# A change to a kernel

A Trainium2 kernel in Tile. Each change is traced through the code before it is run; then its result is given, and at the end why.

## The inputs

From the reference program:

~~~python
D_MODEL = 1024
BATCH = 1
SEQ = 256
DEPTH = 2
DEC_BATCH = 8
DEC_SEQ = 8
PAST_LEN = 2048
PAGE_SIZE = 128
EPS = 1e-6
FFN_DIM = 2816
RET_HEADS = 4
RET_DK = 128
RET_DV = 256
RET_QK_W = RET_HEADS * RET_DK
RET_V_W = RET_HEADS * RET_DV
RET_CHUNK = 128
ROPE_BASE = 10000.0
S5_GROUP = 16
S5_WIDTH = D_MODEL
S5_GROUPS = S5_WIDTH // S5_GROUP
S5_STATE = 64
SSD_INNER = 2 * D_MODEL
SSD_HEADDIM = 64
SSD_HEADS = SSD_INNER // SSD_HEADDIM
SSD_GROUPS = 4
SSD_HPG = SSD_HEADS // SSD_GROUPS
SSD_STATE = 128
SSD_CONV = 4
SSD_CHUNK = 128
SSD_CONV_DIM = SSD_INNER + 2 * SSD_GROUPS * SSD_STATE
N_BRANCH = 3
IN_SPLITS = (RET_QK_W, RET_QK_W, RET_V_W, RET_V_W, S5_WIDTH, SSD_INNER, SSD_CONV_DIM, SSD_HEADS, N_BRANCH * D_MODEL)
IN_DIM = sum(IN_SPLITS)
IN_OFFSETS = tuple(int(o) for o in np.cumsum(IN_SPLITS)[:-1])
kernel_name = "hybrid_retention_s5_ssd_gated_step"
_first_inputs = setup_inputs
_narrow_inputs = setup_inputs
~~~

The reference program's inputs, by name, type and shape:

~~~text
x_prompt: float32 [1, 256, 1024]
x_sample: float32 [8, 8, 1024]
state_ret: float32 [2, 8, 4, 128, 256]
state_s5: float32 [2, 8, 64, 64, 2]
state_ssm: float32 [2, 8, 32, 64, 128]
state_conv: float32 [2, 8, 3, 3072]
ffn1_norm: float32 [2, 1024]
ffn1_w_gu: float32 [2, 1024, 5632]
ffn1_w_down: float32 [2, 2816, 1024]
mix_norm: float32 [2, 1024]
w_in: float32 [2, 1024, 12320]
ret_ln_g: float32 [2, 1024]
ret_w_o: float32 [2, 1024, 1024]
s5_a_re: float32 [2, 64, 64]
s5_a_im: float32 [2, 64, 64]
s5_log_dt: float32 [2, 64]
s5_b_re: float32 [2, 64, 64, 16]
s5_b_im: float32 [2, 64, 64, 16]
s5_c_re: float32 [2, 64, 16, 64]
s5_c_im: float32 [2, 64, 16, 64]
s5_d: float32 [2, 1024]
s5_w_glu: float32 [2, 1024, 2048]
ssd_conv_w: float32 [2, 4, 3072]
ssd_conv_b: float32 [2, 3072]
ssd_dt_bias: float32 [2, 32]
ssd_a_log: float32 [2, 32]
ssd_d: float32 [2, 32]
ssd_norm: float32 [2, 2048]
ssd_w_o: float32 [2, 2048, 1024]
w_out: float32 [2, 1024, 1024]
ffn2_norm: float32 [2, 1024]
ffn2_w_gu: float32 [2, 1024, 5632]
ffn2_w_down: float32 [2, 2816, 1024]
final_norm: float32 [1024]
~~~

## The kernel

This version passes the check below. Parts that the changes do not touch are left out, as marked.

~~~python
from contextlib import ExitStack
import math
import numpy as np
import concourse.bass as bass
import concourse.tile as tile
from concourse import mybir
F32 = mybir.dt.float32
F32R = mybir.dt.float32r
I32 = mybir.dt.int32
AF = mybir.ActivationFunctionType
ALU = mybir.AluOpType
PSUM = bass.MemoryType.PSUM
DRAM = bass.MemoryType.DRAM
D = 1024
KD = 8
LP = 256
NB = 8
LS = 8
NS = NB * LS
T = LP + NS
# ... lines 21 to 24 left out
RH = 4
# ... lines 26 to 29 left out
CH = 1024
CK = 4
NC = LP // CK
NK = T // CK
# ... lines 34 to 37 left out
FIRST = 1000
FK = 3
FX = 40
DTL = 3
URAW = 6
NPRI = 200
AHEAD = 120
# ... lines 45 to 53 stand in the diff
    t8 = np.arange(NS) % LS
# ... lines 55 to 66 stand in the diff
            pick[32 * b + t, 8 * b + t] = 1
    put("pick", pick)
    put("eye16", np.tile(np.eye(16, dtype=f), (8, 1)))
# ... lines 70 to 76 stand in the diff
    k1[:, 0] = 0
    put("kmask", k1)
    sg = np.where(np.arange(128) < 64, 1.0, -1.0)[:, None]
    put("tps", (sg * TWO_PI).astype(f))
    lay = np.zeros((2, 2, NS, 2, 128), f)
    for q, hl, js in ((0, 0, (0, 2)), (0, 1, (1,)), (1, 0, (0, 1)), (1, 1, (2,))):
        for b in range(NB):
# ... lines 84 to 92 stand in the diff
        o += v.shape[1]
    return np.ascontiguousarray(np.concatenate(list(parts.values()), 1)), off
def build_tabs():
    f = np.float32
    half = 64
    inv = (10000.0 ** (-np.arange(half, dtype=f) / f(half))).astype(f)
    pos = np.concatenate([np.arange(LP), np.tile(PAST + np.arange(LS), NB)]).astype(f)
    ang = (pos[None, :] * inv[:, None]).astype(f).astype(np.float64)
    cos, sin = np.cos(ang), np.sin(ang)
    tabs = np.zeros((128, 8, T))
    tabs[:, 0] = np.concatenate([cos, cos], 0)
    tabs[:, 1] = np.concatenate([-sin, sin], 0)
    lg = np.log1p(-np.exp2(-5.0 - np.arange(RH)))
    d0 = np.arange(LP)[None, :] - np.arange(128)[:, None]
    ds = np.arange(NS)[None, :] - np.arange(NS)[:, None]
# ... lines 108 to 114 stand in the diff
    sc[:, LP::LS] = 0
    tabs[:, 7] = sc
    return tabs.astype(f)
CONSTS, COFF = build_consts()
TABS = build_tabs()
COLS, _o = {}, 0
for _n, _w in (("ffn1_norm", 8), ("mix_norm", 8), ("ffn2_norm", 8), ("ret_ln_g", 8), ("s5_dg", 16), ("ssd_norm", 16),
# ... lines 122 to 125 left out
def _view(t, shape):
    n = 1
    for d in shape:
        n *= d
    t = t[:, :n]
    if len(shape) == 1:
        return t
    names = "abcd"[:len(shape)]
    return t.rearrange(f"p ({' '.join(names)}) -> p {' '.join(names)}", **dict(zip(names, shape)))
class Trunk:
    def __init__(self, tc, ap, depth, es):
        self.tc, self.nc, self.ap, self.depth = tc, tc.nc, ap, depth
        self.uid = 0
        P = lambda n, b, **kw: es.enter_context(tc.tile_pool(name=n, bufs=b, **kw))
        self.cp = P("consts", 1)
        self.wr = P("wraw", 3)
        self.wh = P("whi", 2)
        self.wl = P("wlo", 2)
# ... lines 144 to 150 stand in the diff
        self.dr = P("dr", 1, space=DRAM)
    def soon(self):
        return self.tc.high_priority(offset=SOON)
    def nm(self, s):
        self.uid += 1
        return f"{s}_{self.uid}"
    def t(self, dt=F32):
        return self.tp.tile([128, T], dt, tag="t", name=self.nm("t"))
    def tv(self, *shape, dt=F32):
        return _view(self.t(dt), shape)
    def A(self, *shape, dt=F32):
        return _view(self.pA.tile([128, 1152], dt, tag="A", name=self.nm("A")), shape)
    def B(self, *shape, dt=F32):
# ... lines 164 to 169 stand in the diff
        return t
    def s(self, tag, shape, dt=F32, bufs=None, pool=None):
        return (pool or self.sm).tile(list(shape), dt, tag=tag, name=self.nm(tag), bufs=bufs)
    def ps(self):
        return self.pb.tile([128, 512], F32, tag="b", name=self.nm("pb"))
    def pps(self):
        return self.pp.tile([128, 512], F32, tag="p", name=self.nm("pp"))
    def setup(self):
        nc, ap = self.nc, self.ap
        self.X = []
        for k in range(KD):
# ... lines 181 to 183 left out
            self.X.append(x)
        self.cols = [self.cp.tile([128, ap["cols"].shape[2]], F32, name=f"cols{l}") for l in range(self.depth)]
        nc.gpsimd.dma_start(out=self.cols[0], in_=ap["cols"][0])
        self.C = {}
        o0 = COFF["lay"][0]
        cb = self.cp.tile([128, o0], F32, name="cb")
        nc.gpsimd.dma_start(out=cb, in_=ap["consts"][:, :o0])
        self.C = {k: cb[:, o:o + w] for k, (o, w) in COFF.items() if o < o0}
        ones = self.cp.tile([128, 3, 128], F32, name="ones")
# ... lines 193 to 196 left out
        for n in (D, 512):
            o32 = self.cp.tile([128, 32], F32, name=f"ones32_{n}")
            nc.vector.memset(o32, 32.0 / n)
            self.ones32[n] = o32
        self.toep = self.dr.tile([128, G5 // 2, 128], F32, name="toep")
    def setup_mix(self):
        nc, ap = self.nc, self.ap
        for l in range(1, self.depth):
            nc.gpsimd.dma_start(out=self.cols[l], in_=ap["cols"][l])
        o0 = COFF["lay"][0]
        exact = self.cp.tile([128, CONSTS.shape[1] - o0], F32R, name="exact")
        for k, (o, w) in COFF.items():
            if o >= o0:
                raw = self.A(w)
# ... lines 211 to 221 stand in the diff
        yield
    def col(self, l, name, i):
        o = COLS[name][0] + i
        return self.cols[l][:, o:o + 1]
    def stream(self, name, l, width=128):
        nc = self.nc
        src = self.ap[name][l]
        n = src.shape[1]
        def gen():
            for c in range(0, n, CH):
                w = min(CH, n - c)
                raw = self.s("wraw", [128, CH], pool=self.wr)
                hi = self.s("whi", [128, CH], F32R, pool=self.wh)
                lo = self.s("wlo", [128, CH], F32R, pool=self.wl)
                with self.tc.high_priority(offset=AHEAD):
                    nc.sync.dma_start(out=raw[:, :w], in_=src[:, c:c + w])
                    nc.scalar.activation(hi[:, :w], raw[:, :w], AF.Copy)
                    nc.vector.tensor_tensor(lo[:, :w], raw[:, :w], hi[:, :w].bitcast(F32), op=ALU.subtract)
                for b in range(0, w, width):
                    yield hi[:, b:b + width], lo[:, b:b + width]
        return gen()
    def proj(self, st, xs, p=None):
# ... lines 244 to 246 left out
        n = len(xs)
        for k, (xh, xl) in enumerate(xs):
            wh, wl = next(st)
            nc.tensor.matmul(p[:, :T], wh, xh, start=k == 0, stop=False)
            nc.tensor.matmul(p[:, :T], wh, xl, start=False, stop=False)
            nc.tensor.matmul(p[:, :T], wl, xh, start=False, stop=k == n - 1)
        return p
    def split(self, src, hi=None):
        nc = self.nc
        hi = self.t(F32R)
        lo = self.t(F32R)
        nc.scalar.activation(hi, src, AF.Copy)
        nc.vector.tensor_tensor(lo, src, hi.bitcast(F32), op=ALU.subtract)
        return hi, lo
    ROWS = ((0, 0, 128), (128, 0, 128), (192, 64, 64))
    def rstd(self, tiles, n, then=None):
        nc = self.nc
        V = nc.vector
        pm = self.ps()
# ... lines 266 to 269 left out
        for i, x in enumerate(tiles):
# ... lines 271 to 274 left out
            if four:
                o = 32 * (i % 4)
                nc.tensor.matmul(pm[o:o + 32, :T], self.ones32[n], q, start=i < 4, stop=i >= len(tiles) - 4,
                                 tile_position=(0, o))
            else:
                qs.append(q)
        if four:
            q = self.t()
            nc.scalar.activation(q, pm[:, :T], AF.Copy)
            qs.append(q)
# ... lines 285 to 291 left out
        V.tensor_tensor(q, y, y, op=ALU.mult)
        V.tensor_tensor(h, v, q, op=ALU.mult)
        V.scalar_tensor_tensor(h, h, -10.0 / 3, h, op0=ALU.add, op1=ALU.mult)
        V.scalar_tensor_tensor(y, h, 5.0, y, op0=ALU.add, op1=ALU.mult)
        V.scalar_tensor_tensor(q, y, 0.140625, y, op0=ALU.mult, op1=ALU.mult)
        V.tensor_tensor(h, v, q, op=ALU.mult)
        V.tensor_scalar(h, h, -0.1875, 0.5625, op0=ALU.mult, op1=ALU.add)
        V.tensor_tensor(y, y, h, op=ALU.mult)
        pr = self.ps()
        for b, (_, o, m) in enumerate(self.ROWS):
            nc.tensor.matmul(pr[:, 128 * b:128 * b + m], y[:, b:b + 1].to_broadcast([128, 128]), self.C["ident"][:, o:o + m],
                             start=True, stop=True)
        r = self.t()
        nc.scalar.activation(r, pr[:, :T], AF.Copy)
        return r
    def scaled(self, l, name):
        nc = self.nc
        out = []
        def pair(k):
            g = self.col(l, name, k)
            hi = self.t(F32R)
            lo = self.t(F32R)
            nc.scalar.activation(hi, self.X[k], AF.Copy, scale=g)
            nc.vector.scalar_tensor_tensor(lo, self.X[k], g, hi.bitcast(F32), op0=ALU.mult, op1=ALU.subtract)
            out.append((hi, lo))
        with self.tc.high_priority(offset=NPRI):
            return out, self.rstd(self.X, D, pair)
    def norm(self, l, name, r):
        nc = self.nc
        hs = []
        for k in range(KD):
            h = self.t()
            nc.vector.scalar_tensor_tensor(h, self.X[k], self.col(l, name, k), r, op0=ALU.mult, op1=ALU.mult)
            hs.append(self.split(h))
# ... lines 326 to 336 left out
    def ffn(self, l, which, *sides, xd=None):
        nc = self.nc
        V = nc.vector
# ... lines 340 to 343 left out
        def gate(i):
            p = self.proj(st, h)
            hid[i] = self.t()
            V.tensor_tensor(hid[i], p[:, :T], r, op=ALU.mult)
            nc.scalar.activation(hid[i], hid[i], AF.Silu)
            V.tensor_tensor(hid[i], hid[i], r, op=ALU.mult)
        def up(i):
            p = self.proj(st, h)
            V.tensor_tensor(hid[i], hid[i], p[:, :T], op=ALU.mult)
            hid[i] = self.split(hid[i])
        def down(m, half):
            p = self.proj(sd, hid[half * KF // 2:(half + 1) * KF // 2])
            V.scalar_tensor_tensor(self.X[m], p[:, :T], 0.5, self.X[m], op0=ALU.mult, op1=ALU.add)
# ... lines 357 to 359 left out
        for half in range(2):
            main += [lambda i=i, f=f: f(i) for i in range(half * KF // 2, (half + 1) * KF // 2) for f in (gate, up)]
            main += [lambda m=m, half=half: down(m, half) for m in range(KD)]
        self.weave(main, *sides)
    DT_STEPS = 5
    def ssd_dt(self, l, h, r):
        nc, C = self.nc, self.C
        p = self.proj(self.stream("w_dt", l), h)
        y = self.t()
        nc.vector.tensor_tensor(y, p[:, :T], r, op=ALU.mult)
# ... lines 370 to 373 left out
        nc.scalar.activation(e, e, AF.Exp)
# ... lines 375 to 384 left out
        nc.vector.scalar_tensor_tensor(q, q, 1.0, z, op0=ALU.add, op1=ALU.mult)
        dt = self.t()
        nc.vector.scalar_tensor_tensor(dt, q, 2.0, y, op0=ALU.mult, op1=ALU.add)
        ea = self.s("ea", [128, 1])
        nc.scalar.activation(ea, self.col(l, "a_log", 0), AF.Exp)
        dta = self.t()
# ... lines 391 to 396 stand in the diff
                                cv[:, :, 127:128].to_broadcast([128, 2, 128]), op=ALU.subtract)
        sv = cum[:, LP:].rearrange("p (b t) -> p b t", b=NB)
        nc.vector.tensor_tensor(nrev[:, LP:].rearrange("p (b t) -> p b t", b=NB), sv,
                                sv[:, :, LS - 1:LS].to_broadcast([128, NB, LS]), op=ALU.subtract)
        w = self.t()
        nc.scalar.activation(w[:, :128], nrev[:, :128], AF.Exp, scale=-1.0, bias=cum[:, LP - 1:LP])
        nc.scalar.activation(w[:, 128:], nrev[:, 128:], AF.Exp, scale=-1.0)
        nc.vector.tensor_tensor(w, w, dt, op=ALU.mult)
        smk = C["smk"]
        nc.vector.tensor_scalar(dt, dt, smk[:, 0:1], None, op0=ALU.mult)
        for i, x in ((1, cum), (2, nrev), (3, w)):
            nc.vector.scalar_tensor_tensor(dt, x, smk[:, i:i + 1], dt, op0=ALU.mult, op1=ALU.add)
        yield
# ... lines 410 to 436 stand in the diff
        pc = self.ps()
        for hf in range(2):
# ... lines 439 to 445 stand in the diff
        p = self.proj(st, h)
        W = 3 + LP + NB * 11
        xp = self.s("xpad", [128, W], bufs=3)
        xs = xp[:, 3 + LP:].rearrange("p (b t) -> p b t", b=NB)
        nc.gpsimd.memset(xp[:, 0:3], 0.0)
        nc.gpsimd.tensor_copy(xs[:, :, 0:3], self.cst[:, j].rearrange("p (b r) -> p b r", b=NB))
        pv, xv = p[:, LP:T].rearrange("p (b t) -> p b t", b=NB), xs[:, :, 3:]
        with self.soon():
            if r is None:
                nc.scalar.activation(xp[:, 3:3 + LP], p[:, :LP], AF.Copy)
                nc.scalar.activation(xv, pv, AF.Copy)
            else:
                nc.vector.tensor_tensor(xp[:, 3:3 + LP], p[:, :LP], r[:, :LP], op=ALU.mult)
                nc.vector.tensor_tensor(xv, pv, r[:, LP:].rearrange("p (b t) -> p b t", b=NB), op=ALU.mult)
        nc.gpsimd.tensor_copy(self.cso[:, j, 0:3], xp[:, LP:LP + 3])
        nc.gpsimd.tensor_copy(self.cso[:, j, 3:].rearrange("p (b r) -> p b r", b=NB), xs[:, :, 8:11])
        n = W - 3
        acc = self.s("acc", [128, W], bufs=2)
        nc.scalar.activation(acc[:, :n], xp[:, :n], AF.Identity, scale=self.col(l, "conv_w", 4 * i),
                             bias=self.col(l, "conv_b", i))
# ... lines 466 to 469 left out
        nc.scalar.activation(out[:, :LP], acc[:, :LP], AF.Silu)
        nc.scalar.activation(out[:, LP:].rearrange("p (b t) -> p b t", b=NB),
                             acc[:, 3 + LP:].rearrange("p (b t) -> p b t", b=NB)[:, :, :LS], AF.Silu)
        return out
    def ssd_in(self, l, h, st, g, out, hs=None, r=None):
        nc, ap = self.nc, self.ap
        def unit(j):
# ... lines 477 to 480 left out
            if hs is not None and j < NRAW:
                out.append(self.conv(l, hs, st, XBC[6 * g + j], j, r))
            else:
                out.append(self.conv(l, h(), st, XBC[6 * g + j], j))
# ... lines 485 to 487 left out
    def ssd_part(self, q, st, ys, merged):
        nc = self.nc
        def unit(m):
            p = self.proj(st, ys[q])
            with self.soon():
                if q == 0:
                    a = self.t()
                    nc.scalar.activation(a, p[:, :T], AF.Copy)
                    merged.append(a)
# ... lines 497 to 508 stand in the diff
        n = hl.shape[1]
        for hf in range(2):
            p = self.ps()
            nc.tensor.matmul(p[:, :n], self.C["lay"][:, (2 * q + hf) * 128:(2 * q + hf + 1) * 128], hl, start=True, stop=True)
            nc.scalar.activation(out[:, hf], p[:, :n], AF.Copy)
    SSD_STEPS = 18
# ... lines 515 to 521 stand in the diff
            nc.gpsimd.dma_start(out=h0[i], in_=ap["ssm_in"][l][:, g, 2 * i:2 * i + 2])
# ... lines 523 to 595 stand in the diff
            po = self.ps()
            for b in range(4):
                nc.tensor.matmul(po[32 * b:32 * b + 32, :], cpd[:, 4 * hf + b], h0[2 * hf + b // 2][:, b % 2], start=True,
                                 stop=True)
            yo = yos[hf] = self.S(512)
            f = ec[:, hf, 32 * g:32 * g + 8].unsqueeze(2).to_broadcast([128, 8, 64])
            V.tensor_tensor(yo.rearrange("p (r c) -> p r c", r=8), po.rearrange("p (r c) -> p r c", r=8), f, op=ALU.mult)
        def update(i):
            for b in (2 * i, 2 * i + 1):
                hb = h0[i][:, b % 2]
# ... lines 606 to 613 stand in the diff
            pst = self.ps()
            for b in range(2):
                nc.tensor.matmul(pst, bt[:, b * 128:(b + 1) * 128], xw[:, b], start=b == 0, stop=b == 1)
            so = self.S(512)
            S.activation(so, pst, AF.Copy)
            nc.gpsimd.dma_start(out=ap["ssm_p"][l][:, g], in_=so)
# ... lines 620 to 644 left out
        for hf in range(2):
            pT = self.ps()
            for q in range(4):
                nc.tensor.transpose(pT[:, q * 128:(q + 1) * 128], yos[hf][:, q * 128:(q + 1) * 128], C["ident"])
            for q in range(4):
                yv = xs[q][:, LP + 32 * hf:LP + 32 * hf + 32].rearrange("p (b t) -> p b t", b=4)
                pv = pT[:, q * 128:(q + 1) * 128].rearrange("p (b t) -> p b t", b=4)[:, :, :LS]
                V.tensor_tensor(yv, yv, pv, op=ALU.add)
        yield
    def ssd_gate(self, l, h, g, ys, stz, out):
        nc = self.nc
        def unit(i):
            pz = self.proj(stz, h())
            z = self.t()
            with self.soon():
                nc.scalar.activation(z, pz[:, :T], AF.Silu)
# ... lines 661 to 664 left out
            for i in range(4):
                nc.vector.scalar_tensor_tensor(ys[i], ys[i], self.col(l, "ssd_norm", 4 * g + i), r,
                                               op0=ALU.mult, op1=ALU.mult)
                out.append(self.split(ys[i]))
# ... lines 669 to 671 left out
    def ret_qk(self, l, h, rot):
        nc = self.nc
        sts = {}
        def unit(nme, hd):
# ... lines 676 to 681 left out
            with self.soon():
                nc.scalar.activation(sw[0:64], p[64:128, :T], AF.Copy)
                nc.scalar.activation(sw[64:128], p[0:64, :T], AF.Copy)
                nc.vector.tensor_tensor(o, p[:, :T], cos, op=ALU.mult)
            nc.vector.tensor_tensor(sw, sw, sin, op=ALU.mult)
            nc.vector.tensor_tensor(o, o, sw, op=ALU.add)
            rot[nme, hd] = o
        return [lambda n=n, hd=hd: unit(n, hd) for n in "qk" for hd in range(RH)]
    def ret_v(self, l, h, v, vs):
        nc = self.nc
        sts = []
        def unit(nh):
            if not sts:
                sts.append(self.stream("w_v", l, 512))
            vt = self.B(3, 512)
            pv = [self.pps() for _ in range(3)]
            for k in range(KD):
# ... lines 699 to 715 stand in the diff
    def ret_head(self, l, hd, rot, v, vs, out):
        nc, C, ap = self.nc, self.C, self.ap
        V, S = nc.vector, nc.scalar
        kd = C["kdec"].rearrange("p (b h) -> p b h", b=3)
        s0 = [self.A(4, 256) for _ in range(2)]
        for i in range(2):
            nc.gpsimd.dma_start(out=s0[i], in_=ap["ret_in"][l][:, hd, 4 * i:4 * i + 4])
        mk, qd = self.tab(2 + hd), self.tab(6)
        q, k = rot["q", hd], rot["k", hd]
        vv, VS = v[hd // 2], vs[hd // 2]
        c8 = float(np.exp(LS * np.log1p(-np.exp2(-5.0 - hd))))
# ... lines 727 to 751 stand in the diff
            py = self.ps()
            for b in range(4):
                nc.tensor.matmul(py[32 * b:32 * b + 32, :256], qp[:, 4 * hf + b], s0[b // 2][:, 2 * (b % 2) + hf], start=True, stop=True,
                                 tile_position=(0, 32 * b))
            y = self.tv(256)
            S.activation(y, py[:, :256], AF.Copy)
            ys.append(y)
        yield
        os = []
        for e in range(2):
            vc = slice(hd % 2 * 256 + e * 128, hd % 2 * 256 + e * 128 + 128)
# ... lines 763 to 769 stand in the diff
            o = self.t()
            S.activation(o, po[:, :T], AF.Copy)
            os.append(o)
            yield
        vh = slice(hd % 2 * 256, hd % 2 * 256 + 256)
        pp = self.ps()
        for b in range(2):
            nc.tensor.matmul(pp[:, :256], kt[:, b], vv[:, b, vh], start=b == 0, stop=b == 1)
        rp = self.tv(256)
        S.activation(rp, pp[:, :256], AF.Copy)
        nc.gpsimd.dma_start(out=ap["ret_p"][l][:, hd], in_=rp)
        for b2 in range(NB // 2):
            pu = self.ps()
            rows = slice(32 * b2, 32 * b2 + 24)
            for hf in range(2):
                nc.tensor.matmul(pu[:, hf * 256:(hf + 1) * 256], KT[rows, hf], VS[rows, hf, vh], start=True, stop=True)
            sv = s0[b2 // 2][:, 2 * (b2 % 2):2 * (b2 % 2) + 2].rearrange("p b e -> p (b e)")
            V.scalar_tensor_tensor(sv, sv, c8, pu, op0=ALU.mult, op1=ALU.add)
            if b2 % 2:
                nc.gpsimd.dma_start(out=ap["ret_s"][l][:, hd, 4 * (b2 // 2):4 * (b2 // 2) + 4], in_=s0[b2 // 2])
                yield
        pm = self.ps()
        for e in range(2):
            nc.tensor.matmul(pm[:, :T], self.ones[256], os[e], start=e == 0, stop=e == 1)
        for e in range(2):
            V.tensor_tensor(os[e], os[e], pm[:, :T], op=ALU.subtract)
        out[hd] = os, self.rstd(os, 256)
        yield
    def ret_gate(self, l, h, hd, st, heads):
        nc = self.nc
        def unit(e):
            pg = self.proj(st, h())
            sg = self.t()
            nc.scalar.activation(sg, pg[:, :T], AF.Silu)
            os, r = heads[hd]
            nc.vector.scalar_tensor_tensor(os[e], sg, self.col(l, "ret_ln_g", 2 * hd + e), os[e], op0=ALU.mult, op1=ALU.mult)
            nc.vector.tensor_tensor(os[e], os[e], r, op=ALU.mult)
        return [lambda e=e: unit(e) for e in range(2)]
    def exp_exact(self, x, n):
        nc = self.nc
        k, r, u = (self.tv(n) for i in range(3))
        nc.vector.tensor_scalar(k, x, 1.4426950408889634, MAGIC, op0=ALU.mult, op1=ALU.add)
        nc.vector.tensor_scalar(k, k, MAGIC, None, op0=ALU.subtract)
        nc.vector.scalar_tensor_tensor(r, k, -0.693359375, x, op0=ALU.mult, op1=ALU.add)
        nc.vector.scalar_tensor_tensor(r, k, 2.12194440e-4, r, op0=ALU.mult, op1=ALU.add)
        nc.scalar.activation(r, r, AF.Tanh, scale=0.5)
# ... lines 816 to 818 left out
        ki = self.tv(n, dt=I32)
        nc.vector.tensor_scalar(ki, k, 127.0, 8388608.0, op0=ALU.add, op1=ALU.mult)
        out = self.tv(n)
        nc.vector.tensor_tensor(out, r, ki.bitcast(F32), op=ALU.mult)
        return out
    def frac(self, out, a, shift, tmp):
# ... lines 825 to 828 left out
        nc.vector.tensor_scalar(tmp, a, MAGIC, None, op0=ALU.add)
        nc.vector.tensor_scalar(tmp, tmp, MAGIC, None, op0=ALU.subtract)
        nc.vector.tensor_tensor(out, a, tmp, op=ALU.subtract)
    def s5_params(self, l, Q):
        nc, C, ap = self.nc, self.C, self.ap
        V = nc.vector
        pr = self.tv(3, G5)
# ... lines 836 to 839 left out
        th, k, r, rh, rl, x, em, u = (self.tv(G5) for i in range(8))
        V.tensor_tensor(th, dt, aim, op=ALU.mult)
        V.tensor_scalar(k, th, 1.0 / (2 * math.pi), MAGIC, op0=ALU.mult, op1=ALU.add)
        V.tensor_scalar(k, k, MAGIC, None, op0=ALU.subtract)
# ... lines 844 to 848 left out
        V.tensor_scalar(rh, r, 4096.0, MAGIC, op0=ALU.mult, op1=ALU.add)
        V.tensor_scalar(rh, rh, MAGIC, 1.0 / 4096, op0=ALU.subtract, op1=ALU.mult)
        V.tensor_tensor(rl, r, rh, op=ALU.subtract)
        yield
        V.tensor_tensor(x, dt, are, op=ALU.mult)
        nc.scalar.activation(em, x, AF.Tanh, scale=0.5)
        V.tensor_scalar(u, em, -1.0, 1.0, op0=ALU.mult, op1=ALU.add)
        V.reciprocal(u, u)
        V.scalar_tensor_tensor(em, em, 2.0, u, op0=ALU.mult, op1=ALU.mult)
# ... lines 858 to 860 left out
        V.tensor_scalar(M[:, :, 3:4], em.unsqueeze(2), 1.0, None, op0=ALU.add)
        V.tensor_tensor(M[:, :, 2:3], M[:, :, 3:4], M[:, :, 3:4], op=ALU.mult)
        V.tensor_tensor(M[:, :, 0:2], M[:, :, 2:4], M[:, :, 2:3].to_broadcast([128, G5, 2]), op=ALU.mult)
        yield
        jb = C["pw"].unsqueeze(1).to_broadcast([128, G5, CK + 1])
        V.tensor_tensor(A, rh.unsqueeze(2).to_broadcast([128, G5, CK + 1]), jb, op=ALU.mult)
        self.frac(A, A, 0, E)
        V.tensor_tensor(E, rl.unsqueeze(2).to_broadcast([128, G5, CK + 1]), jb, op=ALU.mult)
        V.tensor_tensor(A, A, E, op=ALU.add)
# ... lines 870 to 872 left out
        nc.scalar.activation(PI, A, AF.Sin, scale=TWO_PI)
        nc.scalar.activation(PR, B2, AF.Sin, scale=TWO_PI)
        yield
        nr, ni, fr, fi, s2 = (self.tv(G5) for i in range(5))
        nc.scalar.activation(s2, r, AF.Sin, scale=TWO_PI / 2)
        V.tensor_tensor(nr, em, PR[:, :, CK - 1], op=ALU.mult)
        V.tensor_tensor(s2, s2, s2, op=ALU.mult)
        V.scalar_tensor_tensor(nr, s2, -2.0, nr, op0=ALU.mult, op1=ALU.add)
        V.tensor_tensor(PR, PR, M, op=ALU.mult)
        V.tensor_tensor(PI, PI, M, op=ALU.mult)
        V.tensor_copy(ni, PI[:, :, CK - 1])
        yield
        V.tensor_tensor(u, are, are, op=ALU.mult)
        V.tensor_tensor(x, aim, aim, op=ALU.mult)
        V.tensor_tensor(u, u, x, op=ALU.add)
        V.reciprocal(u, u)
        V.tensor_tensor(fr, nr, are, op=ALU.mult)
        V.tensor_tensor(x, ni, aim, op=ALU.mult)
        V.tensor_tensor(fr, fr, x, op=ALU.add)
        V.tensor_tensor(fr, fr, u, op=ALU.mult)
        V.tensor_tensor(fi, ni, are, op=ALU.mult)
        V.tensor_tensor(x, nr, aim, op=ALU.mult)
        V.tensor_tensor(fi, fi, x, op=ALU.subtract)
        V.tensor_tensor(fi, fi, u, op=ALU.mult)
        yield
        fA, fB = (self.tv(G5) for i in range(2))
        S = nc.scalar
        lo, up = slice(0, 64), slice(64, 128)
        S.activation(fA[lo], fr[lo], AF.Copy)
        S.activation(fA[up], fi[up], AF.Copy)
        S.activation(fB[lo], fi[lo], AF.Copy, scale=-1.0)
        S.activation(fB[up], fr[up], AF.Copy)
        bA = fA.unsqueeze(2).to_broadcast([128, G5, CK])
        bB = fB.unsqueeze(2).to_broadcast([128, G5, CK])
# ... lines 907 to 909 left out
        V.tensor_tensor(aC, aC, E8, op=ALU.add)
        V.tensor_tensor(bC, PR[:, :, 1:], bB, op=ALU.mult)
        V.tensor_tensor(E8, PI[:, :, 1:], bA, op=ALU.mult)
        V.tensor_tensor(bC, bC, E8, op=ALU.subtract)
        yield
        S.activation(aO[lo], PR[lo], AF.Copy)
        S.activation(aO[up], PI[up], AF.Copy, scale=-1.0)
        S.activation(bO[lo], PI[lo], AF.Copy, scale=-1.0)
        S.activation(bO[up], PR[up], AF.Copy, scale=-1.0)
# ... lines 919 to 925 left out
        kdr = self.dr.tile([2, 8, 4, 16, 64], F32, name=self.nm("kd"))
        Q.update(last=last, aO=aO, bO=bO, aC=aC, bC=bC, p8=p8, i8=i8, m8=m8, r8=r8, pk=pk, kdr=kdr)
    def s5_tables(self, l, Q, blk):
        nc, C, ap = self.nc, self.C, self.ap
        V, S = nc.vector, nc.scalar
        NG = 8
        gs = slice(NG * blk, NG * blk + NG)
        pk = Q["pk"][:, blk]
        bc = self.S(4, NG, 16)
        nc.gpsimd.dma_start(out=bc, in_=ap["s5_bc"][l][:, blk])
        od, ccf, tmp = self.A(1152), self.A(512), self.A(640)
        ob = od[:, :640].rearrange("p (g j c) -> p g j c", g=NG, j=CK + 1)
        cc = ccf.rearrange("p (q s j c) -> p q s j c", q=4, s=2, j=CK)
        def times(dst, a, b, x, y, g, n):
            sh = [128, n, dst.shape[2], 16]
            tv = tmp[:, :n * dst.shape[2] * 16].rearrange("p (g j c) -> p g j c", g=n, c=16)
# ... lines 942 to 949 left out
        pt = self.ps()
        for p in range(4):
            nc.tensor.transpose(pt[:, p * 128:(p + 1) * 128], ccf[:, p * 128:(p + 1) * 128], C["ident"])
# ... lines 953 to 1009 left out
    def s5_u(self, l, st, ud, m, h, r=None):
# ... lines 1011 to 1013 left out
        uv, pv = u.rearrange("p (t k) -> p k t", t=CK), p[:, :T].rearrange("p (k t) -> p k t", t=CK)
# ... lines 1015 to 1021 left out
    def s5_block(self, l, Q, ud, yd, blk):
        nc, C, ap = self.nc, self.C, self.ap
        V, S = nc.vector, nc.scalar
        lo, up = slice(0, 64), slice(64, 128)
        NG = 8
        gs = slice(NG * blk, NG * blk + NG)
        pk = Q["pk"][:, blk]
        od, cp, rt = self.A(1152), self.A(1024), self.A(1024)
# ... lines 1030 to 1049 left out
        vv, sw = (self.S(NG, NC) for _ in range(2))
# ... lines 1051 to 1055 left out
        V.tensor_tensor(sw, sw, sn, op=ALU.mult)
        V.tensor_tensor(vv, vv, sw, op=ALU.add)
# ... lines 1058 to 1078 left out
        V.tensor_tensor_scan(fl(vv), dm, fl(vv), initial=0.0, op0=ALU.mult, op1=ALU.add)
# ... lines 1080 to 1082 left out
        V.tensor_tensor(vv, vv, cs, op=ALU.mult)
        V.tensor_tensor(sw, sw, sn, op=ALU.mult)
# ... lines 1085 to 1090 left out
        py = self.ps()
# ... lines 1092 to 1117 left out
    def layer(self, l):
        nc, ap = self.nc, self.ap
        V = nc.vector
# ... lines 1121 to 1132 left out
        S = {n: self.stream(w, l) for n, w in (("u", "w_u"), ("x", "w_xbc"), ("z", "w_z"), ("o", "ssd_w_o"), ("t2", "w_gate2"),
                                               ("g", "w_g"))}
# ... lines 1135 to 1164 left out
        PL = ((), (), (0,), (1, 2), (3, 4), (5, 6), (7,))
        P = lambda i: [s5(*PL[i])] if PL[i] else []
# ... lines 1167 to 1253 left out
def layout(i):
# ... lines 1255 to 1296 left out
    cr, ci = (a[n].transpose(0, 3, 1, 2) for n in ("s5_c_re", "s5_c_im"))
    bc = np.stack([np.concatenate([t, t], 1) for t in (br, bi, cr, ci)], 2)
# ... lines 1299 to 1332 left out
~~~

## The check

Each version is built for the chip and then run in the instruction-level simulator with its race detector on. The run must end, and the outputs must be finite and agree with the reference within bounds. A version can fail by a data race, a semaphore race, a deadlock, NaN or inf, wrong values, a read of memory that it has not written, or a refusal by the build. The simulator fills memory that was never written with NaN and refuses most reads of bytes that still belong to an earlier tile. Tile gives a tile its slot at its first write; tiles of one tag take their slots in the order in which the code first writes them, while other ready work may be reordered; a deadlock over slots is found when the kernel is built.

## Change 1, to the kernel above

~~~diff
--- before.py
+++ after.py
@@ -45,9 +45,9 @@
 def build_consts():
     f = np.float32
     parts = {}
-    def put(name, a):
+    def put(name, a, at=0):
         full = np.zeros((128,) + a.shape[1:], f)
-        full[: a.shape[0]] = a
+        full[at: at + a.shape[0]] = a
         parts[name] = full.reshape(128, -1)
     put("ident", np.eye(128, dtype=f))
     lg = np.log1p(-np.exp2(-5.0 - np.arange(RH)))
@@ -55,12 +55,12 @@
     kd = np.zeros((128, 3, RH))
     for blk in range(2):
         kd[:, blk] = 128 ** -0.5 * np.exp((LP - 1 - (blk * 128 + np.arange(128)))[:, None] * lg[None, :])
-    kd[:NS, 2] = 128 ** -0.5 * np.exp((LS - 1 - t8)[:, None] * lg[None, :])
+    kd[NS:, 2] = 128 ** -0.5 * np.exp((LS - 1 - t8)[:, None] * lg[None, :])
     put("kdec", kd.astype(f))
     tri = (np.arange(128)[None, :] >= np.arange(128)[:, None]).astype(f)
     same = np.arange(NS)[:, None] // LS == np.arange(NS)[None, :] // LS
     put("tri", tri)
-    put("tri_s", tri[:NS, :NS] * same)
+    put("tri_s", tri[:NS, :NS] * same, NS)
     pick = np.zeros((128, 32), f)
     for b in range(4):
         for t in range(LS):
@@ -70,7 +70,7 @@
     p = np.arange(128)
     r, s = p % 8, (p // 8) % 4
     put("smk", (s[:, None] == np.arange(4)[None, :]).astype(f))
-    put("rsel", ((8 * (p // 32) + r)[:, None] == np.arange(32)).astype(f))
+    put("quad", (p[:, None] // 32 == np.arange(4)[None, :]).astype(f))
     put("pw", np.broadcast_to(np.arange(CK, -1, -1, dtype=f), (128, CK + 1)))
     put("kk", np.broadcast_to(float(CK) * np.arange(NC, dtype=f), (128, NC)))
     k1 = np.ones((128, NC), f)
@@ -84,9 +84,7 @@
             for j in js:
                 for t in range(LS):
                     lay[q, hl, 8 * b + t, b // 4, 32 * (b % 4) + 8 * j + t] = 1
-    put("lay", lay.transpose(1, 2, 0, 3, 4).reshape(128, 2, 2, 128))
-    sel = ((r[:, None] == np.arange(8)) & (s[:, None] < 2)).astype(f)
-    put("sel", sel)
+    put("lay", lay[:, ::-1].transpose(1, 2, 0, 3, 4).reshape(128, 2, 2, 128))
     off, o = {}, 0
     for k, v in parts.items():
         off[k] = (o, v.shape[1])
@@ -108,7 +106,7 @@
     same = (ds >= 0) & (np.arange(NS)[None, :] // LS == np.arange(NS)[:, None] // LS)
     for h in range(RH):
         tabs[:, 2 + h, :LP] = 128 ** -0.5 * np.where(d0 >= 0, np.exp(np.maximum(d0, 0) * lg[h]), 0.0)
-        tabs[:NS, 2 + h, LP:] = 128 ** -0.5 * np.where(same, np.exp(np.where(same, ds, 0) * lg[h]), 0.0)
+        tabs[NS:, 2 + h, LP:] = 128 ** -0.5 * np.where(same, np.exp(np.where(same, ds, 0) * lg[h]), 0.0)
         tabs[:, 6, h * NS:(h + 1) * NS] = np.exp((np.arange(NS) % LS + 1.0) * lg[h])
     sc = np.ones((128, T))
     sc[:, [0, 128]] = 0
@@ -144,7 +142,8 @@
         self.tp = P("t", NT)
         self.pA = P("a", NA)
         self.pB = P("b", 4)
-        self.pS = P("s", 6)
+        self.pS = P("s", 7)
+        self.pC = P("c", 4)
         self.sm = P("sm", 1)
         self.pp = P("pp", 4, space=PSUM)
         self.pb = P("pb", 4, space=PSUM)
@@ -164,6 +163,10 @@
         return _view(self.pB.tile([128, 1536], dt, tag="B", name=self.nm("B")), shape)
     def S(self, *shape, dt=F32):
         return _view(self.pS.tile([128, 640], dt, tag="S", name=self.nm("S")), shape)
+    @staticmethod
+    def block(x, b):
+        o = b * 128 if b < 2 else T - 128
+        return x[:, o:o + 128]
     def tab(self, i):
         t = self.t()
         self.nc.gpsimd.dma_start(out=t, in_=self.ap["tabs"][:, i])
@@ -211,11 +214,6 @@
                 nc.gpsimd.dma_start(out=raw, in_=ap["consts"][:, o:o + w])
                 self.C[k] = exact[:, o - o0:o - o0 + w]
                 nc.vector.tensor_copy(self.C[k], raw)
-        onef = self.tv(128)
-        nc.vector.memset(onef, 1.0)
-        oner = self.cp.tile([128, 128], F32R, name="oner")
-        nc.vector.tensor_copy(oner, onef)
-        self.oner = oner
         self.pad = [self.cp.tile([128, NB, 32], F32, name=f"pad{i}") for i in range(2)]
         for p in self.pad:
             nc.vector.memset(p, 0.0)
@@ -391,6 +389,12 @@
         nc.vector.tensor_scalar(dta, dt, ea, -1.0, op0=ALU.mult, op1=ALU.mult)
         cum = self.t()
         nc.vector.tensor_tensor_scan(cum, self.tab(7), dta, initial=0.0, op0=ALU.mult, op1=ALU.add)
+        cd = self.dr.tile([128, T], F32, name=self.nm("cd"))
+        nc.gpsimd.dma_start(out=cd, in_=cum)
+        ce = self.s("ce", [128, NB])
+        ced = self.dr.tile([128, NB], F32, name=self.nm("ced"))
+        nc.scalar.activation(ce, cum[:, LP:].rearrange("p (b t) -> p b t", b=NB)[:, :, LS - 1], AF.Copy)
+        nc.gpsimd.dma_start(out=ced, in_=ce)
         nrev = self.t()
         cv = cum[:, :LP].rearrange("p (c t) -> p c t", c=2)
         nc.vector.tensor_tensor(nrev[:, :LP].rearrange("p (c t) -> p c t", c=2), cv,
@@ -410,27 +414,14 @@
         tk = self.s("tk", [128, 3, 128])
         pt = self.ps()
         for b in range(3):
-            m = 128 if b < 2 else NS
-            nc.tensor.transpose(pt[:m, b * 128:(b + 1) * 128], dt[:, b * 128:b * 128 + m], C["ident"])
-        nc.scalar.activation(tk[:, :2].rearrange("p a b -> p (a b)"), pt[:, :256], AF.Copy)
-        nc.scalar.activation(tk[:NS, 2], pt[:NS, 256:384], AF.Copy)
-        hi = self.t(F32R)
-        nc.scalar.activation(hi, cum, AF.Copy)
-        lo = self.t()
-        nc.vector.tensor_tensor(lo, cum, hi.bitcast(F32), op=ALU.subtract)
-        tmp = self.t()
-        nc.vector.tensor_scalar(tmp, hi.bitcast(F32), smk[:, 0:1], None, op0=ALU.mult)
-        chl = self.t(F32R)
-        nc.vector.scalar_tensor_tensor(chl, lo, smk[:, 1:2], tmp, op0=ALU.mult, op1=ALU.add)
-        yield
-        cr = self.tv(32, NB, dt=F32R)
-        cend = chl.bitcast(F32)[:, LP:].rearrange("p (b t) -> p b t", b=NB)[:, :, LS - 1]
-        nc.vector.tensor_tensor(cr, C["rsel"].unsqueeze(2).to_broadcast([128, 32, NB]),
-                                cend.unsqueeze(1).to_broadcast([128, 32, NB]), op=ALU.mult)
-        pe = self.ps()
-        nc.tensor.matmul(pe[:, :256], self.oner, cr.rearrange("p r b -> p (r b)"), start=True, stop=True)
+            nc.tensor.transpose(pt[:, b * 128:(b + 1) * 128], self.block(dt, b), C["ident"])
+        nc.scalar.activation(tk.rearrange("p a b -> p (a b)"), pt[:, :384], AF.Copy)
+        yield
         dec = self.s("dec", [128, 4, 8, NB], bufs=1)
-        nc.scalar.activation(dec.rearrange("p g r b -> p (g r b)"), pe[:, :256], AF.Exp)
+        nc.gpsimd.dma_start(out=dec.rearrange("p g r b -> p g (r b)"),
+                            in_=ced.rearrange("(g s r) b -> g s (r b)", g=4, s=4)[:, 0].partition_broadcast(128))
+        decf = dec.rearrange("p g r b -> p (g r b)")
+        nc.scalar.activation(decf, decf, AF.Exp)
         yield
         cpad = self.pad[1]
         nc.vector.tensor_copy(cpad[:, :, :LS], cum[:, LP:].rearrange("p (b t) -> p b t", b=NB))
@@ -439,7 +430,7 @@
             nc.tensor.transpose(pc[:, hf * 128:(hf + 1) * 128], cpad[:, 4 * hf:4 * hf + 4].rearrange("p b t -> p (b t)"), C["ident"])
         ec = self.s("ec", [128, 2, 128], bufs=1)
         nc.scalar.activation(ec.rearrange("p a b -> p (a b)"), pc[:, :256], AF.Exp)
-        self.dtq = (tk, chl, dec, ec)
+        self.dtq = (tk, cd, dec, ec)
         yield
     def conv(self, l, h, st, i, j, r=None):
         nc = self.nc
@@ -497,12 +488,12 @@
                 else:
                     nc.vector.tensor_tensor(merged[m], merged[m], p[:, :T], op=ALU.add)
         return [lambda m=m: unit(m) for m in range(KD)]
-    def stack(self, psum, name):
-        nc = self.nc
-        n = psum.shape[1]
+    def stack(self, rows, name):
+        nc = self.nc
+        n = rows.shape[1]
         hl = self.S(n, dt=F32R)
-        nc.scalar.activation(hl[:NS], psum, AF.Copy)
-        nc.vector.tensor_tensor(hl[NS:], psum, hl[:NS].bitcast(F32), op=ALU.subtract)
+        nc.scalar.activation(hl[NS:], rows, AF.Copy)
+        nc.vector.tensor_tensor(hl[:NS], rows, hl[NS:].bitcast(F32), op=ALU.subtract)
         return hl
     def spread(self, hl, q, out):
         nc = self.nc
@@ -515,7 +506,13 @@
     def ssd_group(self, l, g, xin):
         nc, C, ap = self.nc, self.C, self.ap
         V, S = nc.vector, nc.scalar
-        tk, chl, dec, ec = self.dtq
+        tk, cd, dec, ec = self.dtq
+        bcs = []
+        for i in range(4):
+            bc = self.pC.tile([128, 2, T], F32, tag="C", name=self.nm("C"))
+            rows = cd[32 * g + 2 * i:32 * g + 2 * i + 2].rearrange("r t -> (r t)")
+            nc.gpsimd.dma_start(out=bc.rearrange("p r t -> p (r t)"), in_=rows.partition_broadcast(128))
+            bcs.append(bc)
         B, Cc, *xs = xin
         h0 = [self.A(2, 512) for _ in range(4)]
         for i in range(4):
@@ -523,73 +520,76 @@
         pc = self.ps()
         nc.tensor.matmul(pc[:, 0:256], B[:, 0:128], Cc[:, 0:256], start=True, stop=True)
         nc.tensor.matmul(pc[:, 256:384], B[:, 128:256], Cc[:, 128:256], start=True, stop=True)
-        nc.tensor.matmul(pc[:NS, 384:448], B[:, LP:], Cc[:, LP:], start=True, stop=True)
+        nc.tensor.matmul(pc[:, 384:448], self.block(B, 2), Cc[:, LP:], start=True, stop=True)
         cb = self.S(448)
         for o in (0, 256):
             V.tensor_tensor(cb[:, o:o + 128], pc[:, o:o + 128], C["tri"], op=ALU.mult)
         S.activation(cb[:, 128:256], pc[:, 128:256], AF.Copy)
-        V.tensor_tensor(cb[:NS, 384:], pc[:NS, 384:448], C["tri_s"][:NS], op=ALU.mult)
+        V.tensor_tensor(cb[:, 384:], pc[:, 384:448], C["tri_s"], op=ALU.mult)
         pt = self.ps()
         for b in range(3):
-            m = 128 if b < 2 else NS
-            nc.tensor.transpose(pt[:m, b * 128:(b + 1) * 128], B[:, b * 128:b * 128 + m], C["ident"])
+            nc.tensor.transpose(pt[:, b * 128:(b + 1) * 128], self.block(B, b), C["ident"])
         bt = self.tv(256)
         S.activation(bt, pt[:, :256], AF.Copy)
-        BT = self.tv(2, 128, dt=F32R)
-        self.spread(self.stack(pt[:NS, 256:384], "bh"), 1, BT)
+        hl = self.stack(pt[NS:, 256:384], "bh")
+        BT = []
+        for hf in range(2):
+            p = self.ps()
+            nc.tensor.matmul(p[:, :128], C["lay"][:, (2 + hf) * 128:(3 + hf) * 128], hl, start=True, stop=True)
+            b4 = self.S(4, 128, dt=F32R)
+            V.tensor_tensor(b4, p[:, :128].unsqueeze(1).to_broadcast([128, 4, 128]),
+                            C["quad"].unsqueeze(2).to_broadcast([128, 4, 128]), op=ALU.mult)
+            BT.append(b4)
         cpd = self.pad[g % 2]
         S.activation(cpd[:, :, :LS], Cc[:, LP:].rearrange("p (b t) -> p b t", b=NB), AF.Copy)
         yield
         xdt = self.B(3, 512)
         xw = self.B(2, 512)
         for b in range(3):
-            m = 128 if b < 2 else NS
             px = self.ps()
             for i in range(4):
-                nc.tensor.transpose(px[:m, i * 128:(i + 1) * 128], xs[i][:, b * 128:b * 128 + m], C["ident"])
-            pv = px[:m].rearrange("p (r c) -> p r c", r=8)
+                nc.tensor.transpose(px[:, i * 128:(i + 1) * 128], self.block(xs[i], b), C["ident"])
+            pv = px.rearrange("p (r c) -> p r c", r=8)
             for dst, s in ((xdt, 0), (xw, 3)):
-                f = tk[:m, b, 32 * g + 8 * s:32 * g + 8 * s + 8].unsqueeze(2).to_broadcast([m, 8, 64])
+                f = tk[:, b, 32 * g + 8 * s:32 * g + 8 * s + 8].unsqueeze(2).to_broadcast([128, 8, 64])
                 if s == 3 and b == 2:
-                    xws = self.S(512)[:NS]
-                    V.tensor_tensor(xws.rearrange("p (r c) -> p r c", r=8), pv, f, op=ALU.mult)
+                    xws = self.S(512)[NS:]
+                    V.tensor_tensor(xws.rearrange("p (r c) -> p r c", r=8), pv[NS:], f[NS:], op=ALU.mult)
                 else:
-                    V.tensor_tensor(dst[:m, b].rearrange("p (r c) -> p r c", r=8), pv, f, op=ALU.mult)
+                    V.tensor_tensor(dst[:, b].rearrange("p (r c) -> p r c", r=8), pv, f, op=ALU.mult)
             yield
         XW = self.A(2, 512, dt=F32R)
         self.spread(self.stack(xws, "xh"), 0, XW)
         yield
-        ls = self.S(8, NS)[:NS]
+        ls = self.S(8, NS)
         lms = {}
         def decays(q):
             lm = lms[q] = self.B(4, 384)
             for e in range(4):
                 r = 2 * q + e
-                pl = self.ps()
-                nc.tensor.matmul(pl[:, :T], C["sel"][32 * g:32 * g + 32, r:r + 1].to_broadcast([32, 128]),
-                                 chl[32 * g:32 * g + 32, :], start=True, stop=True)
+                bc = bcs[r // 2][:, r % 2]
                 for o, i0, b, s in ((0, 0, 0, 1), (128, 128, 0, 2), (256, 128, 1, 1)):
                     c = 32 * g + 8 * s + r
-                    S.activation(lm[:, e, o:o + 128], pl[:, i0:i0 + 128], AF.Relu, scale=-1.0, bias=tk[:, b, c:c + 1])
+                    S.activation(lm[:, e, o:o + 128], bc[:, i0:i0 + 128], AF.Relu, scale=-1.0, bias=tk[:, b, c:c + 1])
                 c = 32 * g + 8 + r
-                S.activation(ls[:, r], pl[:NS, LP:T], AF.Relu, scale=-1.0, bias=tk[:NS, 2, c:c + 1])
+                S.activation(ls[:, r], bc[:, LP:], AF.Relu, scale=-1.0, bias=tk[:, 2, c:c + 1])
             lv = ls[:, 2 * q:2 * q + 4]
             S.activation(lm[:, :2], lm[:, :2], AF.Exp, scale=-1.0)
             S.activation(lv, lv, AF.Exp, scale=-1.0)
             S.activation(lm[:, 2:], lm[:, 2:], AF.Exp, scale=-1.0)
-            V.tensor_tensor(lv, lv, cb[:NS, 384:].unsqueeze(1).to_broadcast([NS, 4, NS]), op=ALU.mult)
+            V.tensor_tensor(lv, lv, cb[:, 384:].unsqueeze(1).to_broadcast([128, 4, NS]), op=ALU.mult)
             for e in (0, 2):
                 V.tensor_tensor(lm[:, e:e + 2], lm[:, e:e + 2], cb[:, :384].unsqueeze(1).to_broadcast([128, 2, 384]), op=ALU.mult)
         def inside(q):
             lm = lms[q - q % 2][:, q % 2 * 2:]
             py = self.ps()
-            for e in range(2):
-                r = 2 * q + e
-                o = py[64 * e:64 * e + 64]
-                xc = slice(64 * r, 64 * r + 64)
+            hv = [(e, py[64 * e:64 * e + 64], slice(64 * (2 * q + e), 64 * (2 * q + e) + 64)) for e in range(2)]
+            for e, o, xc in hv:
                 nc.tensor.matmul(o[:, 0:256], xdt[:, 0, xc], lm[:, e, 0:256], start=True, stop=False)
+            for e, o, xc in hv:
                 nc.tensor.matmul(o[:, 128:256], xdt[:, 1, xc], lm[:, e, 256:384], start=False, stop=True)
-                nc.tensor.matmul(o[:, 256:320], xdt[:NS, 2, xc], ls[:, r], start=True, stop=True)
+            for e, o, xc in hv:
+                nc.tensor.matmul(o[:, 256:320], xdt[:, 2, xc], ls[:, 2 * q + e], start=True, stop=True)
             V.scalar_tensor_tensor(xs[q], xs[q], self.col(l, "ssd_d", 4 * g + q), py[:, :T], op0=ALU.mult, op1=ALU.add)
         yos = {}
         def given(hf):
@@ -606,8 +606,7 @@
                 hv = hb.rearrange("p (r c) -> p r c", r=8)
                 V.tensor_tensor(hv, hv, dec[:, g, :, b].unsqueeze(2).to_broadcast([128, 8, 64]), op=ALU.mult)
                 pu = self.ps()
-                rows = slice(32 * (b % 4), 32 * (b % 4) + 24)
-                nc.tensor.matmul(pu, BT[rows, b // 4], XW[rows, b // 4], start=True, stop=True)
+                nc.tensor.matmul(pu, BT[b // 4][:, b % 4], XW[:, b // 4], start=True, stop=True)
                 V.tensor_tensor(hb, hb, pu, op=ALU.add)
             nc.gpsimd.dma_start(out=ap["ssm_s"][l][:, g, 2 * i:2 * i + 2], in_=h0[i])
         def prompt():
@@ -699,17 +698,14 @@
                 wh, wl = next(sts[0])
                 xh, xl = h()[k]
                 for b in range(3):
-                    m = 128 if b < 2 else NS
-                    c = slice(b * 128, b * 128 + m)
-                    nc.tensor.matmul(pv[b][:m], xh[:, c], wh, start=k == 0, stop=False)
-                    nc.tensor.matmul(pv[b][:m], xl[:, c], wh, start=False, stop=False)
-                    nc.tensor.matmul(pv[b][:m], xh[:, c], wl, start=False, stop=k == KD - 1)
+                    nc.tensor.matmul(pv[b], self.block(xh, b), wh, start=k == 0, stop=False)
+                    nc.tensor.matmul(pv[b], self.block(xl, b), wh, start=False, stop=False)
+                    nc.tensor.matmul(pv[b], self.block(xh, b), wl, start=False, stop=k == KD - 1)
             for b in range(3):
-                m = 128 if b < 2 else NS
-                nc.scalar.activation(vt[:m, b], pv[b][:m], AF.Copy)
+                nc.scalar.activation(vt[:, b], pv[b], AF.Copy)
             v.append(vt)
             VS = self.A(2, 512, dt=F32R)
-            self.spread(self.stack(vt[:NS, 2], "vh"), 0, VS)
+            self.spread(self.stack(vt[NS:, 2], "vh"), 0, VS)
             vs.append(VS)
         return [lambda nh=nh: unit(nh) for nh in range(2)]
     RET_STEPS = 8
@@ -727,25 +723,23 @@
         pc = self.ps()
         nc.tensor.matmul(pc[:, 0:256], k[:, 0:128], q[:, 0:256], start=True, stop=True)
         nc.tensor.matmul(pc[:, 256:384], k[:, 128:256], q[:, 128:256], start=True, stop=True)
-        nc.tensor.matmul(pc[:NS, 384:448], k[:, LP:], q[:, LP:], start=True, stop=True)
+        nc.tensor.matmul(pc[:, 384:448], self.block(k, 2), q[:, LP:], start=True, stop=True)
         sc = self.S(448)
         V.tensor_tensor(sc[:, :256], pc[:, :256], mk[:, :256], op=ALU.mult)
         V.tensor_tensor(sc[:, 256:384], pc[:, 256:384], mk[:, :128], op=ALU.mult)
-        V.tensor_tensor(sc[:NS, 384:], pc[:NS, 384:448], mk[:NS, LP:], op=ALU.mult)
+        V.tensor_tensor(sc[:, 384:], pc[:, 384:448], mk[:, LP:], op=ALU.mult)
         qp = self.pad[hd % 2]
         V.tensor_tensor(qp[:, :, :LS], q[:, LP:].rearrange("p (b t) -> p b t", b=NB),
                         qd[:, hd * NS:(hd + 1) * NS].rearrange("p (b t) -> p b t", b=NB), op=ALU.mult)
         yield
         pt = self.ps()
         for b in range(3):
-            m = 128 if b < 2 else NS
-            nc.tensor.transpose(pt[:m, b * 128:(b + 1) * 128], k[:, b * 128:b * 128 + m], C["ident"])
+            nc.tensor.transpose(pt[:, b * 128:(b + 1) * 128], self.block(k, b), C["ident"])
         kt = self.S(3, 128)
         for b in range(3):
-            m = 128 if b < 2 else NS
-            S.activation(kt[:m, b], pt[:m, b * 128:(b + 1) * 128], AF.Copy, scale=kd[:m, b, hd:hd + 1])
+            S.activation(kt[:, b], pt[:, b * 128:(b + 1) * 128], AF.Copy, scale=kd[:, b, hd:hd + 1])
         KT = self.tv(2, 128, dt=F32R)
-        self.spread(self.stack(kt[:NS, 2], "kh"), 1, KT)
+        self.spread(self.stack(kt[NS:, 2], "kh"), 1, KT)
         yield
         ys = []
         for hf in range(2):
@@ -763,7 +757,7 @@
             po = self.ps()
             nc.tensor.matmul(po[:, 0:256], vv[:, 0, vc], sc[:, 0:256], start=True, stop=False)
             nc.tensor.matmul(po[:, 128:256], vv[:, 1, vc], sc[:, 256:384], start=False, stop=True)
-            nc.tensor.matmul(po[:, 256:320], vv[:NS, 2, vc], sc[:NS, 384:], start=True, stop=False)
+            nc.tensor.matmul(po[:, 256:320], vv[:, 2, vc], sc[:, 384:], start=True, stop=False)
             for hf in range(2):
                 nc.tensor.matmul(po[:, 256 + 32 * hf:288 + 32 * hf], ys[hf][:, e * 128:e * 128 + 128], C["pick"],
                                  start=False, stop=hf == 1)
~~~

### Trace

1. The diff, hunk by hunk.
 - Consts: `put` gains `at`. `kdec` and `tri_s` sample rows move to 64..127, `rsel` becomes `quad` [128,4], `lay` is reversed in hi/lo, and `sel` goes.
 - `build_tabs`: tabs 2..5 sample rows move to `NS:`.
 - Pools: "s" 6 to 7, new "c" with 4 buffers. `block` is added, `oner` removed.
 - `ssd_dt`: `cum` goes to DRAM `cd`, and its ends go through `ce` to DRAM `ced`. `tk` is full height, `dec` arrives by DMA, `dtq` carries `cd`.
 - `stack`: input on partitions 64..127.
 - `ssd_group`: four `bcs`, full-height sample operands, masked `BT` tiles, reordered `inside`.
 - `update`: K becomes 128.
 - `ret_v` and `ret_head`: block 2 at full height.

2. `block(x, 2)` starts at T-128 = 320-128 = 192, so it covers columns 192..319. After a transpose, rows 0..63 are prompt tokens 192..255 and rows 64..127 are the 64 sample tokens. For b=0 and b=1 the offsets are 0 and 128. No index passes 320.

3. Are the constants on the same rows? `full[at: at + a.shape[0]]` with at=64 and 64 rows fills 64..127 for `tri_s`, and rows 0..63 stay zero. `kd[NS:, 2]` takes 64 values from `t8`; its top rows are zero. `tabs[NS:, 2 + h, LP:]` is [64,64]. All three match step 2.

4. Does `lay` match `stack`? `hl[NS:]` now receives hi and `hl[:NS]` receives lo. `lay[:, ::-1]` reverses the hl axis before the transpose to (hl, row, q, half, col), so rows 0..63 hold the lo pattern and 64..127 the hi pattern. Token b=5, t=3 is row 43 of its half in both. The subtraction reads `rows` and `hl[NS:]`, both starting at partition 64, so the quadrant mismatch hazard for two SBUF inputs on the Vector engine does not arise. For `kt` and `vt` both inputs are SBUF; for B the rows are PSUM, a single PSUM input. The output at partition 0 is no second input.

5. `quad` is put before `lay`, so its offset is below `o0` and it loads with `cb` in `setup`. After `lay` nothing remains, so `exact` is 512 columns, filled by the `setup_mix` loop. The printed readers of `oner`, `sel`, `rsel` are all replaced.

6. `ssd_dt`: does `cum` hold the right head on each row? The old selection used hi on s=0 rows and lo on s=1 rows of one head, then summed them, so rows 32g+8s+r are copies over s. `cd[32g+2i : 32g+2i+2]` reads s=0 rows: for g=3, i=3 rows 102 and 103, heads r=6 and 7. `bcs[r // 2][:, r % 2]` picks r=6 as tile 3 row 0. Correct, without the former two-part rounding.

7. `dec`: `ce` is [128,8] at sample ends. `ced` viewed as (g s r) b with g=4, s=4 and `[:, 0]` gives rows 32g+r as 64 contiguous values, r outer and b inner. The destination is [128,4,64], equal to `p g (r b)`. Exp runs in place after the load. `update` reads `dec[:, g, :, b]`, the same order. The source repeats by broadcast, which a DMA source may do; each destination element is named once.

8. Is DRAM write before read ordered? The Trainium skill's DMA page says a dependent DMA needs the first one's completion semaphore. `cd` and `ced` are pool tiles, whole-tile writes followed by slice reads in code order, so dependency tracking adds those waits. Names come from `nm`, hence unique per layer; `kdr` in the same pool has the same form. `ce` has one buffer, and layer 1 waits for layer 0's store, which needs nothing later.

9. `tk`: three 128-column transposes write all of `pt[:, :384]`, one copy writes all of `tk`. No row is unwritten. The count of yields after line 409 is three before and three after, so `DT_STEPS` holds.

10. Pool "c": each group writes four tiles and `decays` reads them. The next group's loads wait for the previous group's Relu reads, which precede them if groups run in turn. The driver is left out. Bytes: 4*2560 plus one 2560 is 12800 more, less 512 for `oner` and small constants. NT and NA are left out, so no total can be formed.

11. Sample scores: `pc[:, 384:448]` is 128 by 64 from `block(B, 2)`, inside one bank. `cb[:, 384:]` multiplies by `tri_s`, zero above row 64. `ls` top rows are exp(-relu) of finite values, at most 1, times zero. `xdt[:, 2]` is fully written from `px` and `tk`. The K=128 product adds only zeros from rows 0..63. No NaN times zero, because every row of B, xs and tk is written.

12. `xws` is `self.S(512)[NS:]`, written from `pv[NS:]` and `f[NS:]`, all at partition 64, and read only through `stack`. The unwritten lower half is never read.

13. `BT`: for hf=1, `lay` columns 384..511 are q=1, half 1. `b4[:, j]` is p times the indicator of quadrant j. For b=6, `BT[1][:, 2]` keeps rows 64..95, and `XW[:, 1]` carries b=6 there. Other quadrants contribute 0. Rows 24..31 of each quadrant are zero in `lay`, so widening from 24 rows changes nothing. Both operands are F32R; the output `b4` is written as F32R by the Vector engine.

14. `inside`: could the interleaving clear another group's bits? The PSUM page says a start clears the bank in the quadrants written. e=0 writes partitions 0..63 and e=1 writes 64..127. Each half keeps its order: start on 0:256, accumulate 128:256, then start on 256:320 once the former sum is complete. The interleaving is harmless.

15. Retention: `sc[:, 384:]` uses the full `mk[:, LP:]`, top zero. `vt[:, b]` and `pv[b]` are 128 rows, K accumulation unchanged. `kt[:, 2]` top is scaled by zero, and `stack(kt[NS:, 2])` takes the rest. These agree with `VS` and `KT` rows 32*b2..+24.

16. Pool "s" slots: within a group `cb`, two `b4`, `xws`, `hl` make five. Later two `b4`, `ls`, two `yos` and `so` make six, or seven if `cb` still lives. Seven slots suffice for one group. Other woven pieces (`vv`, `sw`, `sc`, `kt`) may add, and that weaving is left out; the extra slot covers one of the two long-lived additions, while `BT` no longer takes a "t" tile and `chl` is gone. Open but unproven.

17. Weighing: row placement, masks, DRAM order and PSUM flags all close. The riskiest new access is the broadcast read of `cd` into `bcs`, closed by tile tracking on `cd` and by the s-replicated rows. What remains are slot pressure in "s" and 12 KiB of unseen space. The forecast is a pass, with a build or slot failure as the residue.

Verdict before the run: it passes the check (chance of passing: 79 in 100).

### Result

The version passed the check. It also gave the right result on a Trainium2 chip.

## Why change 1 passed

A near version produced NaN or inf:

~~~text
NonfiniteError: dt.float32@C_782_4483_set:[[640, 128], [1, 128]]_acted has 1444 nonfinite elements, 8.8134765625%
~~~

From that version to this one:

~~~diff
--- before.py
+++ after.py
@@ -70,5 +70,5 @@
     p = np.arange(128)
     r, s = p % 8, (p // 8) % 4
-    put("smk", ((s[:, None] == np.arange(4)[None, :]) * np.array([1, -1, -1, 1])).astype(f))
+    put("smk", (s[:, None] == np.arange(4)[None, :]).astype(f))
     put("quad", (p[:, None] // 32 == np.arange(4)[None, :]).astype(f))
     put("pw", np.broadcast_to(np.arange(CK, -1, -1, dtype=f), (128, CK + 1)))
@@ -571,12 +571,14 @@
                 for o, i0, b, s in ((0, 0, 0, 1), (128, 128, 0, 2), (256, 128, 1, 1)):
                     c = 32 * g + 8 * s + r
-                    S.activation(lm[:, e, o:o + 128], bc[:, i0:i0 + 128], AF.Exp, bias=tk[:, b, c:c + 1])
+                    S.activation(lm[:, e, o:o + 128], bc[:, i0:i0 + 128], AF.Relu, scale=-1.0, bias=tk[:, b, c:c + 1])
                 c = 32 * g + 8 + r
-                S.activation(ls[:, r], bc[:, LP:], AF.Exp, bias=tk[:, 2, c:c + 1])
+                S.activation(ls[:, r], bc[:, LP:], AF.Relu, scale=-1.0, bias=tk[:, 2, c:c + 1])
             lv = ls[:, 2 * q:2 * q + 4]
-            V.scalar_tensor_tensor(lv, lv, 1.0, cb[:, 384:].unsqueeze(1).to_broadcast([128, 4, NS]), op0=ALU.min, op1=ALU.mult)
+            S.activation(lm[:, :2], lm[:, :2], AF.Exp, scale=-1.0)
+            S.activation(lv, lv, AF.Exp, scale=-1.0)
+            S.activation(lm[:, 2:], lm[:, 2:], AF.Exp, scale=-1.0)
+            V.tensor_tensor(lv, lv, cb[:, 384:].unsqueeze(1).to_broadcast([128, 4, NS]), op=ALU.mult)
             for e in (0, 2):
-                V.scalar_tensor_tensor(lm[:, e:e + 2], lm[:, e:e + 2], 1.0, cb[:, :384].unsqueeze(1).to_broadcast([128, 2, 384]),
-                                       op0=ALU.min, op1=ALU.mult)
+                V.tensor_tensor(lm[:, e:e + 2], lm[:, e:e + 2], cb[:, :384].unsqueeze(1).to_broadcast([128, 2, 384]), op=ALU.mult)
         def inside(q):
             lm = lms[q - q % 2][:, q % 2 * 2:]
~~~

The easiest place to break is the decay exponent in the masked half of a score block. `cd` holds running sums that fall with time, so for a later key j and an earlier query i, cum_i - cum_j is positive and can be large. The passing line `AF.Relu, scale=-1.0, bias=tk[:, b, c:c + 1]` forms max(cum_j - cum_i, 0). The next pass, `AF.Exp, scale=-1.0`, therefore never exceeds 1. Causal entries keep their exact decay, and masked ones become 1 before `cb` multiplies them by zero.

The near version negated slots 1 and 2 in `smk` and ran `AF.Exp` directly on the difference, clamping only afterwards with `op0=ALU.min`. The message names a `C` tile with row step 640 (2*T) and 128 columns, marked `acted`. That is the activation on `bc[:, i0:i0 + 128]`, and not the 64-column `ls`. It has 1444 of 16384 elements nonfinite, which is 8.8134765625%. The pair is likely one of the two triangular blocks, since the `i0=128, b=0` block is wholly causal. The check stops on a nonfinite value on the way, so the later `min` cannot save it. That rule comes from the check's text and the message. The near version on a chip: not run.

The trace in hindsight. Step 11 came nearest: "exp(-relu) of finite values, at most 1". It applied this to `ls` alone. The 128-column `lm` blocks, where the near version failed, were never tested for overflow, and step 17 named the broadcast read of `cd` as the riskiest access instead. The row placement, the reversed `lay` and the DRAM round trips were closed soundly in steps 2 to 8. Steps 10 and 16 rested on left-out lines: the group driver, NT, NA and the weaving. The pass settles their open doubts, as the added 12 KiB or so fits and seven "s" slots with four "c" slots do not deadlock.

To carry over. When a decay matrix is formed as an exponential of differences and masked afterwards, check that the exponent is bounded before the `Exp` in the masked half too, because this check stops on an intermediate inf that a later `min` would clamp.
